# A change to a kernel

A Trainium2 kernel in raw Bass. Each change is traced through the code before it is run; then its result is given, and at the end why.

## The inputs

From the reference program:

~~~python
D_MODEL = 1024
BATCH = 1
SEQ = 256
DEPTH = 1
D_MIX = D_MODEL
CONV_CH = D_MIX // 2
CONV_WIDTH = 31
FOX_HEADS = 8
FOX_HEAD_DIM = 64
FOX_WIDTH = FOX_HEADS * FOX_HEAD_DIM
Q_BLOCK = 128
N_MEM = 256
MEM_HEADS = 4
MEM_HEAD_DIM = 128
MEM_INNER = MEM_HEADS * MEM_HEAD_DIM
D_FF = 4 * D_MODEL
EPS = 1e-6
NEG_INF = -1e30
IN_COLS = 2 * CONV_CH + 3 * FOX_WIDTH + FOX_HEADS
N_META = 16
D_MIX_2 = 2 * D_MODEL
SSD_HEAD_DIM = 64
SSD_HEADS = 24
D_SSD = SSD_HEADS * SSD_HEAD_DIM
SSD_GROUPS = 4
SSD_STATE = 128
SSD_CONV = 4
SSD_CHUNK = 128
D_XBC = D_SSD + 2 * SSD_GROUPS * SSD_STATE
D_SC = D_MIX_2 - D_SSD
SC_CONV = 3
D_IN = D_SSD + D_XBC + SSD_HEADS + 3 * D_SC
PEER_HEADS = 8
PEER_KEYS = 128
PEER_EXPERTS = PEER_KEYS * PEER_KEYS
PEER_TOPK = 16
PEER_QDIM = 256
PEER_HALF = PEER_QDIM // 2
PEER_BLOCK = 512
_drawn_inputs = setup_inputs
def setup_inputs(seed=0):
    out = dict(first_inputs(seed))
    for name, value in second_inputs(seed + 1).items():
        if name != "x":
            out[name + "_2"] = value
    return out
def setup_inputs(seed=0):
    import zlib
    import numpy as np
    out = dict(_drawn_inputs(seed))
    spreads = {}
    factors = {'conv_ln_b': 3.039, 'conv_ssd_b_2': 4.47, 'd_skip_2': 4.028, 'g_ffn_2': 3.04}
    for name, (base, spread) in spreads.items():
        noise = np.random.default_rng([zlib.crc32(name.encode()), seed]).standard_normal(out[name].shape)
        drawn = base * np.exp(spread * noise) if base else spread * noise
        out[name] = __import__('jax').numpy.asarray(drawn.astype(out[name].dtype))
    for name, factor in factors.items():
        out[name] = (out[name] * factor).astype(out[name].dtype)
    return out
~~~

## The kernel

This version passes the check below. Parts that the changes do not touch are left out, as marked.

~~~python
from contextlib import ExitStack
import numpy as np
import concourse.bass as bass
from concourse import mybir
P = 128
F32 = mybir.dt.float32
F32R = mybir.dt.float32r
U32 = mybir.dt.uint32
BF16 = mybir.dt.bfloat16
ACT = mybir.ActivationFunctionType
ALU = mybir.AluOpType
AX_X = mybir.AxisListType.X
D = 1024
KT = D // P
T = 256
TT = T // P
EPS = 1e-6
NEG = -1e30
SLOTS = 4
# ... lines 20 to 25 left out
META = 16
# ... lines 27 to 32 left out
SC_T = 4
TM = META + T
# ... lines 35 to 55 left out
COL = {}
# ... lines 57 to 81 left out
        self.eng, self.sem, self.n = eng, sem, 0
# ... lines 83 to 86 left out
    def wait(self, n=None):
        self.eng.wait_ge(self.sem, self.n if n is None else n)
def build(nc, stream, gain_cols, cols, rows, post_gains, x, mem, meta, keys_in, out, h2_spill):
    ctx = ExitStack()
    with ctx:
        def sb(name, shape, dt=F32):
            return ctx.enter_context(nc.sbuf_tensor(name, shape, dt))
        def ps(name, shape):
            return ctx.enter_context(nc.psum_tensor(name, shape, F32))
        def sem(name):
            return ctx.enter_context(nc.semaphore(name))
# ... lines 98 to 101 left out
        X = sb("X", [P, TT, D])
        xh_at = (nc.sbuf_base + 31) // 32 * 32
        xh = sb("xh", [P, KT, TM], F32R)
        xl = sb("xl", [P, KT, TM], F32R)
        ident = sb("ident", [P, P])
        masks_at = (nc.sbuf_base + 31) // 32 * 32
        upper = sb("upper", [P, P])
# ... lines 109 to 114 stand in the diff
        choice_at = (nc.sbuf_base + 31) // 32 * 32
        picks = sb("picks", [P, 3, T])
        numbers = sb("numbers", [P, KEYS])
        arena_at = (nc.sbuf_base + 31) // 32 * 32
        arena = sb("arena", [P, 32 * BLK])
        def at(name, shape, offset, dt=F32, base=None):
            return nc.alloc_sbuf_tensor_at(name, shape, dt, offset=(arena_at if base is None else base) + offset)
        colp = at("colp", [P, N_COLS], 0)
        rowp = at("rowp", [P, N_ROWS], 2304)
        rowg = at("rowg", [P, 3, D], 8768)
# ... lines 125 to 129 left out
        UP = at("UP", [P, CT, CONV_W - 1 + T], 50752)
        CV = at("CV", [P, CT, T], 55328)
        SQ = at("SQ", [P, CT, T], 59424)
        xn = at("xn", [P, 3, D], 63520)
# ... lines 134 to 146 left out
        mlp_act = at("mlp_act", [P, 2, T], 52800)
# ... lines 148 to 153 stand in the diff
        m2h = at("m2h", [P, 16, T], 40576, F32R)
        m2l = at("m2l", [P, 16, T], 56960, F32R)
        XB = at("XB", [P, XBC_T, 3 + TM], 79904)
        XS = at("XS", [P, XBC_T, TM], 102432)
        XT = at("XT", [P, 3, D_SSD], 79904)
        BN = at("BN", [P, 2, 4 * P], 98336)
        XDT = at("XDT", [P, TT, D_SSD], 40576)
        XDD = at("XDD", [P, D_SSD], 56960)
        XDM = at("XDM", [META, D_SSD], 63104)
# ... lines 163 to 190 left out
        peer_ah = at("peer_ah", [P, 2, T], 0, F32R, base=x_at)
        peer_al = at("peer_al", [P, 2, T], 2048, F32R, base=x_at)
        fin_x = at("fin_x", [P, TT, D], 0)
        fin_g = at("fin_g", [P, D], 8192)
        fin_t = at("fin_t", [P, TT, D], 12288)
        fin_j = at("fin_j", [P, TT, D], 20480)
        Y = ps("Y", [P, TT, D])
        AO = ps("AO", [P, 2, 512])
        M = ps("M", [P, 2, 512])
# ... lines 200 to 203 left out
        landed = [sem(f"landed{s}") for s in range(SLOTS)]
        split_hi, split_lo = sem("split_hi"), sem("split_lo")
        w_used = sem("w_used")
        a_free = sem("a_free")
        x_in, mem_in, par_in, row_in = [sem(f"x_in{j}") for j in range(TT)], sem("mem_in"), sem("par_in"), sem("row_in")
        gain_in, rowg_in, y_half = sem("gain_in"), sem("rowg_in"), sem("y_half")
# ... lines 210 to 212 left out
        thin_prod, thin_out = sem("thin_prod"), sem("thin_out")
# ... lines 214 to 220 stand in the diff
        conv_pad = sem("conv_pad")
# ... lines 222 to 228 left out
        post_ss, post_rstd, post_y, x_ready = sem("post_ss"), sem("post_rstd"), sem("post_y"), sem("x_ready")
# ... lines 230 to 249 left out
        ln_var, ln_rstd, fin_rstd = sem("ln_var"), sem("ln_rstd"), sem("fin_rstd")
        fin_in, fin_ss, fin_y, stored = sem("fin_in"), sem("fin_ss"), sem("fin_y"), sem("stored")
        LAST = {k: STREAM[k] + n for k, n in (("qk", 8), ("ag", 8), ("v", 4), ("mk", 4), ("mv", 4), ("wout", 8),
# ... lines 253 to 269 left out
        def down_block(b0, c, n):
# ... lines 271 to 297 stand in the diff
        groups += [("mem", h, 0) for h in range(MEM_H)]
        def members(g):
            kind, n, m = groups[g]
            if kind == "first":
# ... lines 302 to 305 left out
        def peaks(g, first, i=None):
# ... lines 307 to 365 left out
        def _(act):
            step = Steps(act, act_step)
            act.dma_start(gain[:, :], gain_cols).then_inc(gain_in, 16)
            def split(b0, j, i=0):
# ... lines 370 to 372 left out
                if not (type(i) is int and 4 * i + b < 4):
                    act.wait_ge(w_used, i * 4 + (b - 3))
# ... lines 375 to 378 left out
            def mem_scale():
                for k, (src, r, c) in enumerate(pieces()):
                    nc.scalar.activation(xn[0:r, k, :], src, ACT.Square,
                                         accum_out=stat[0:r, k:k + 1]).then_inc(norm_ss, 1)
# ... lines 383 to 386 left out
            def mem_part(k, q):
                _, r, c = pieces()[k]
                g = 2 * k + q
                act.wait_ge(norm_turned, g + 1)
                for i in range(4):
                    kt = 4 * q + i
# ... lines 393 to 414 stand in the diff
                if func is ACT.Copy and type(scale) is float and scale == 1.0:
# ... lines 416 to 428 stand in the diff
                act.wait_ge(thin_prod, i + 1)
                nc.scalar.copy(thin_t[0:width, 0:n], M[0:width, 1, 0:n]).then_inc(thin_out, 1)
# ... lines 431 to 438 left out
            for j in range(8):
# ... lines 440 to 443 left out
                if j == 2:
# ... lines 445 to 447 left out
                    nc.scalar.activation(stat[:, 32:48], stat[:, 32:48], ACT.Ln, bias=1.0).then_inc(f_ln, 1)
# ... lines 449 to 470 left out
            for s in range(8):
# ... lines 472 to 475 left out
                if s == 7:
# ... lines 477 to 481 left out
                    nc.scalar.activation(SQ[:, :, :], CV[:, :, :], ACT.Square).then_inc(ln_sq, 1)
# ... lines 483 to 489 left out
            nc.scalar.activation(UP[:, 0, 0:T], UP[:, 0, 0:T], ACT.Sqrt).then_inc(ln_rstd, 1)
            split(STREAM["wout"] + 4, 1)
            act.wait_ge(ln_y, 1)
            for c in range(CT + 1):
                if c < CT:
                    nc.scalar.activation(SQ[:, c, :], CV[:, c, :], ACT.Silu,
                                         bias=colp[:, COL["ln_b"] + c:COL["ln_b"] + c + 1],
                                         scale=colp[:, COL["ln_g"] + c:COL["ln_g"] + c + 1]).then_inc(ln_silu, 1)
                if c:
                    act.wait_ge(ln_silu, c)
                    nc.scalar.copy(mixh[:, c - 1, :], SQ[:, c - 1, :]).then_inc(ln_hi, 1)
# ... lines 501 to 521 stand in the diff
                split(STREAM["mq"] + 4, j)
                if j:
                    exponents(g0 + j - 1)
            evac("mq", 3, MQ[:, 3, :], scale=-MEM_D ** -0.5)
# ... lines 526 to 535 left out
            turned_back(g0 + 3)
# ... lines 537 to 543 stand in the diff
                def hidden(s, i):
                    b = b0 if type(i) is int and i + s == 0 else b0 + 2 * s - 1
                    act.wait_ge(w_used, i * 4 + (b + 1))
                    nc.scalar.activation(hid[:, s, :], AO[:, s, 0:T], func).then_inc(a_free, 1)
                def high(s, i):
                    act.wait_ge(hid_prod, i * 2 + (base + s + 1))
                    nc.scalar.copy(ah[:, s, :], act_[:, s, :]).then_inc(hid_hi, 1)
# ... lines 551 to 563 left out
                for s in range(2):
# ... lines 565 to 567 left out
                    high(s, i)
# ... lines 569 to 577 stand in the diff
                split(STREAM["xbc"] + 4, j)
# ... lines 579 to 581 left out
            step(nc.scalar.activation(dtz[0:META, 1, 0:24], dtz[0:META, 1, 0:24], ACT.Exp))
# ... lines 583 to 586 left out
            nc.scalar.activation(dtz[0:META, 1, 0:24], dtz[0:META, 1, 0:24], ACT.Ln, bias=1.0).then_inc(dt_ln, 1)
            nc.scalar.activation(dtz[:, 1, 24:72], dtz[:, 1, 24:72], ACT.Ln, bias=1.0).then_inc(dt_ln, 1)
# ... lines 589 to 658 left out
            for j in range(14):
                split(STREAM["wout2"] + 4, j)
                for k in range(6):
                    if TURN_AT[k] == j:
                        c, q = divmod(k, 3)
# ... lines 664 to 670 stand in the diff
                nc.scalar.copy(SCO[:, :, hs, :], M[:, hs % 2, 0:T].rearrange("p (j k) -> p j k", j=TT))\
# ... lines 672 to 678 left out
            def hidden(c, b, s, i=0):
                act.wait_ge(w_used, i * 4 + (b + 1))
# ... lines 681 to 742 left out
            def second(c, s, i, slot):
                act.wait_ge(w_used, c + (TAIL - 1 - (type(c) is int and c == 0)))
# ... lines 745 to 747 left out
            for w in range((KEYS - PAIRED) // WIN):
# ... lines 749 to 756 left out
                if ends[1]:
                    for s in range(4):
                        c = 4 * (g1 - 1) + s
# ... lines 760 to 773 stand in the diff
            def split(b0, j, i=0):
                b = b0 + j
                dve.wait_ge(split_hi, i * 4 + (b + 1))
                s = b % SLOTS
                nc.vector.tensor_tensor(wl[:, s, :], raw[:, s, :], wh[:, s, :].bitcast(F32), ALU.subtract)\
                    .then_inc(split_lo, 1)
# ... lines 780 to 782 left out
            def mem_part(k, q):
                _, r, c = pieces()[k]
                g = 2 * k + q
                dve.wait_ge(norm_hi, g + 1)
                for i in range(4):
                    kt = 4 * q + i
                    ins = nc.vector.scalar_tensor_tensor(
                        out=ml[:, kt, c:c + r], in0=M[:, g % 2, P * i:P * i + r],
# ... lines 791 to 827 stand in the diff
            dve.wait_ge(thin_hi, 1)
            nc.vector.tensor_tensor(thin_l[:, :], colp[:, COL["w_f"]:COL["w_f"] + THIN], thin_h[:, :].bitcast(F32),
                                    ALU.subtract).then_inc(thin_lo, 1)
# ... lines 831 to 836 left out
            def conv(k):
                w, c = taps[k]
                src = UP[:, c, w:w + T]
                if w == 0:
                    dve.wait_ge(conv_pad, c + 2)
                    nc.vector.tensor_scalar(CV[:, c, :], src, col("conv_w", c * CONV_W), col("conv_b", c),
                                            ALU.mult, ALU.add).then_inc(conv_step, 1)
# ... lines 844 to 931 left out
            nc.vector.scalar_tensor_tensor(out=CV[:, :, :], in0=AO[:, 0, 0:T][:, None, :].to_broadcast([P, CT, T]),
                                           scalar=-1.0 / CONV_CH, in1=CV[:, :, :], op0=ALU.mult,
                                           op1=ALU.add).then_inc(ln_xc, 1)
# ... lines 935 to 938 left out
            nc.vector.tensor_scalar(v, AO[:, 1, 0:T], 1.0 / CONV_CH, EPS, ALU.mult, ALU.add).then_inc(ln_var, 1)
# ... lines 940 to 945 left out
            for c in range(CT):
                dve.wait_ge(ln_hi, c + 1)
                nc.vector.tensor_tensor(mixl[:, c, :], SQ[:, c, :], mixh[:, c, :].bitcast(F32), ALU.subtract)\
                    .then_inc(ln_lo, 1)
# ... lines 950 to 964 stand in the diff
            g0 = FOX_GROUPS
# ... lines 966 to 971 left out
            split(STREAM["mq"] + 4, 3)
# ... lines 973 to 979 stand in the diff
            values_low(g0 + 2)
# ... lines 981 to 983 left out
            norm(3)
# ... lines 985 to 990 left out
            def mlp(name, n, hid, act_, ah, al, func, free_base, base):
# ... lines 992 to 1011 left out
                for s in range(2):
# ... lines 1013 to 1017 left out
# ... lines 1018 to 1024 stand in the diff
# ... lines 1025 to 1219 left out
            for j in range(14):
# ... lines 1221 to 1223 left out
                for k in range(6):
                    if TURN_AT[k] == j:
                        c, q = divmod(k, 3)
                        dve.wait_ge(y_hi, k + 1)
                        nc.vector.tensor_tensor(m2l[:, 4 * q:4 * q + 4, P * c:P * c + P],
# ... lines 1229 to 1240 stand in the diff
                return [(SCO[:, j, hs, :], V16[:, j, hs, :], I16[:, j, hs, :]) for j in range(TT)]
# ... lines 1242 to 1246 left out
            for j in range(17):
                hs = j - 1
                if hs >= 0:
                    dve.wait_ge(s_out, hs + 1)
                    for vals, top, pos in lists(hs):
                        first = step(nc.vector.max(top[:, 0:8], vals))
                if hs >= 1:
                    find_second(hs - 1, seen)
                if hs >= 0:
                    step.wait(first)
# ... lines 1257 to 1392 left out
            for w in range((KEYS - PAIRED) // WIN):
# ... lines 1394 to 1403 left out
                if ends[1]:
                    for s in range(4):
# ... lines 1406 to 1418 stand in the diff
            nc.gpsimd.memset(ones[:, :], 1.0).then_inc(consts, 1)
            nc.gpsimd.memset(ident[:, :], 0.0).then_inc(consts, 1)
# ... lines 1421 to 1433 left out
            def inverse_root(dst, src, n, done):
                step(nc.gpsimd.tensor_scalar(dst, src, 1.0 / n, EPS, ALU.mult, ALU.add))
# ... lines 1436 to 1452 stand in the diff
                inverse_root(stat[:, 8 + k:9 + k], stat[:, k:k + 1], D, norm_rstd)
# ... lines 1454 to 1456 left out
            for n, (j, m) in enumerate(((0, later), (1, ones), (1, later))):
                nc.gpsimd.tensor_tensor(DEC[:, :, n, :], zf[:, j, :][:, :, None].to_broadcast([P, FOX_H, P]),
                                        m[:, None, :].to_broadcast([P, FOX_H, P]), ALU.mult).then_inc(dec_done, 1)
            for p in range(3):
# ... lines 1461 to 1467 stand in the diff
                r, o, dst = (META, 96, XDM) if c == 0 else (P, 48, XDD)
                nc.gpsimd.tensor_tensor(dst[0:r, :].rearrange("p (h d) -> p h d", h=SSD_H),
# ... lines 1470 to 1509 left out
            group_norm(0)
# ... lines 1511 to 1526 stand in the diff
                return nc.tensor.matmul(o, a, b, start=start, stop=stop)
            def wide(name, j, rh, rl, n, i=0):
# ... lines 1529 to 1531 left out
                pe.wait_ge(split_lo, i * 4 + (b + 1))
                if not (type(i) is int and 4 * i + e < 2):
                    pe.wait_ge(a_free, i * 4 + (e - 1))
                wide_products(s, e % 2, rh, rl, n).then_inc(w_used, 1)
# ... lines 1536 to 1544 left out
            def flat(s, outs, ah, al, offs, first, last):
                for j in range(len(outs)):
                    for n, o in enumerate(offs):
                        mm(outs[j][n], ah[j], wh[:, s, o:o + 512], first, False)
                        mm(outs[j][n], ah[j], wl[:, s, o:o + 512], False, False)
                        ins = mm(outs[j][n], al[j], wh[:, s, o:o + 512], False, last)
                return ins
            Y4 = [[Y[:, j, 0:512], Y[:, j, 512:1024]] for j in range(TT)]
            def flat_stage(name, kts, ah, al, ready):
                for i, kt in enumerate(kts[:-2]):
# ... lines 1555 to 1557 left out
                    flat(b % SLOTS, Y4, [ah[:, kt, P * j:P * j + P] for j in range(TT)],
                         [al[:, kt, P * j:P * j + P] for j in range(TT)], (0, 512), i == 0, False)\
                        .then_inc(w_used, 1)
                m = len(kts) - 2
                last_two(name, lambda i: ah[:, kts[m + i], :], lambda i: al[:, kts[m + i], :], lambda i: ready(m + i))
            def half_block(b0, half, ah, al, c0, k):
                pe.wait_ge(split_lo, b0 + k + 1)
                for q in range(2):
                    kt = 2 * k + q
# ... lines 1567 to 1570 left out
                ins.then_inc(w_used, 1)
            def mem_part(k, q):
                _, r, _ = pieces()[k]
# ... lines 1574 to 1577 left out
                for i in range(4):
                    kt = 4 * q + i
# ... lines 1580 to 1604 stand in the diff
                    ins = mm(o, l, xh[:, kt, 0:cols], False, kt == KT - 1)
# ... lines 1606 to 1623 stand in the diff
                    e = slice(at + width * kt, at + width * kt + width)
                    mm(o, thin_h[:, e], xh[:, kt, 0:n], kt == 0, False)
                    mm(o, thin_l[:, e], xh[:, kt, 0:n], False, False)
                    ins = mm(o, thin_h[:, e], xl[:, kt, 0:n], False, kt == KT - 1)
# ... lines 1628 to 1747 left out
            def mlp(name, n, ah, al, base):
                b0 = STREAM[name]
                def up(s, i, bank):
                    b = b0 + 2 * s - 1
                    pe.wait_ge(split_lo, i * 4 + (b + 1))
                    pe.wait_ge(a_free, i * 2 + (A_BASE[name] + s - 1))
                    wide_products(b % SLOTS, bank, xh, xl, T).then_inc(w_used, 1)
                def down(b, s, i, first, last):
                    pe.wait_ge(split_lo, i * 4 + (b + 1))
                    pe.wait_ge(hid_lo, i * 2 + (base + s + 1))
                    flat(b % SLOTS, Y4, [ah[:, s, P * j:P * j + P] for j in range(TT)],
                         [al[:, s, P * j:P * j + P] for j in range(TT)], (0, 512), first, last).then_inc(w_used, 1)
# ... lines 1760 to 1763 left out
                with pe.Fori(1, n // 2 - 1) as i:
                    for s in range(2):
                        up(s + 1, i, (s + 1) % 2)
# ... lines 1767 to 1773 stand in the diff
            pe.wait_ge(a_free, A_BASE["xbc"])
            norm(4)
            first_wide(4, TM)
            wide("xbc", 1, xh, xl, TM)
# ... lines 1778 to 1788 left out
            a1, a2, a0 = dtz[:, 3, 24:48], dtz[:, 3, 48:72], dtz[0:META, 3, 0:24]
            mm(M[:, 1, 0:24], upper[:, :], a1, True, True)
            mm(M[:, 1, 24:48], upper[:, :], a2, True, True)
            mm(M[:, 1, 48:72], later[:, :], a1, True, True)
# ... lines 1793 to 1799 stand in the diff
                if n >= len(turned):
                    return
                _, r, t0, q = turned[n]
# ... lines 1803 to 1815 left out
            def sc_wide(n):
                b = STREAM["sc"] + n
                pe.wait_ge(split_lo, b + 1)
# ... lines 1819 to 1978 left out
            def down(n, b, s, i, first, last):
                pe.wait_ge(split_lo, i * 4 + (b + 1))
                pe.wait_ge(hid_lo, n + (FF_CHUNKS + 1))
                flat(b % SLOTS, Y4, [peer_ah[:, s, P * j:P * j + P] for j in range(TT)],
                     [peer_al[:, s, P * j:P * j + P] for j in range(TT)], (0, 512), first, last).then_inc(w_used, 1)
# ... lines 1984 to 1994 left out
                    down(i * 4 + (PAIRED + s), TAIL + s, s % 2, i, False, False)
# ... lines 1996 to 2008 stand in the diff
    from concourse.bass_utils import run_bass_kernel_spmd as _run
    a = {k: np.asarray(v) for k, v in inputs.items()}
    def wide_blocks(w):
        return w.reshape(KT, P, -1, P).transpose(2, 1, 0, 3).reshape(-1, P, BLK)
# ... lines 2013 to 2067 left out
~~~

## The check

Each version is built for the chip and then run in the instruction-level simulator with its race detector on. The run must end, and the outputs must be finite and agree with the reference within bounds. A version can fail by a data race, a semaphore race, a deadlock, NaN or inf, wrong values, a read of memory that it has not written, or a refusal by the build. The simulator fills memory that was never written with NaN and refuses most reads of bytes that still belong to an earlier tile. The race detector takes semaphore waits and drains, with what follows from them, as order. Queue order serves between TensorE's matmuls and transposes, except in the row-tile case below; on another engine it does not order a compute instruction's write after an earlier compute instruction's read, whatever the distance. It also counts as data races, when nothing orders them, two engines on one PSUM bank and 32-partition quadrant, reads included; two matmuls from different row tiles of one tiling mode into one bank and quadrant; and two Pool instructions in which different Q7 cores both read or both write the same 16 partitions, the cores being counted from each operand's start partition. A wait on an engine's compute instruction covers its earlier compute instructions. Most reads of SBUF or PSUM bytes last written under another tensor's name are refused, padding included.

## Change 1, to the kernel above

~~~diff
--- before.py
+++ after.py
@@ -109,6 +109,7 @@
         later = sb("later", [P, P])
         ones = sb("ones", [P, P])
         neg_half = sb("neg_half", [P, 1])
+        eps = sb("eps", [P, 4])
         ranks = sb("ranks", [P, 2, TOPK], BF16)
         gain = sb("gain", [P, GAINS * KT])
         stat = sb("stat", [P, 48])
@@ -148,6 +149,7 @@
         mlp_ah = at("mlp_ah", [P, 2, T], 54848, F32R)
         mlp_al = at("mlp_al", [P, 2, T], 56896, F32R)
         metax = at("metax", [META, D], 126976)
+        junk = at("junk", [P, D], 75808)
         SCX = at("SCX", [P, 3 * SC_T, TM], 8768)
         SP = at("SP", [P, SC_T, 2 + TM], 21824)
         Z = at("Z", [P, TT, D_SSD], 28288)
@@ -214,7 +216,12 @@
         vec_step, act_step, pool_step = sem("vec_step"), sem("act_step"), sem("pool_step")
         norm_ss, norm_rstd, norm_scaled = sem("norm_ss"), sem("norm_rstd"), sem("norm_scaled")
         norm_turned, norm_hi, norm_lo = sem("norm_turned"), sem("norm_hi"), sem("norm_lo")
-        tile_ss, tile_rstd, tile_scaled = sem("tile_ss"), sem("tile_rstd"), sem("tile_scaled")
+        eps_in, half_rows = sem("eps_in"), sem("half_rows")
+        tile_ss, tile_eps, tile_root = sem("tile_ss"), sem("tile_eps"), sem("tile_root")
+        tile_rstd, tile_scaled = sem("tile_rstd"), sem("tile_scaled")
+        meta_ss, meta_rstd, meta_scaled = sem("meta_ss"), sem("meta_rstd"), sem("meta_scaled")
+        meta_turned, meta_hi, meta_lo = sem("meta_turned"), sem("meta_hi"), sem("meta_lo")
+        post_eps, post_root, fin_eps, fin_root = (sem(n) for n in ("post_eps", "post_root", "fin_eps", "fin_root"))
         tile_turned, tile_hi, tile_lo = sem("tile_turned"), sem("tile_hi"), sem("tile_lo")
         first_rows = sem("first_rows")
         v_out, f_prod, mv_out = sem("v_out"), sem("f_prod"), sem("mv_out")
@@ -271,27 +278,18 @@
             return b0 + 2 * c + 2 if c < n - 1 else b0 + 2 * n - 1
         def pieces():
             return [(memx[:, j, :], P, j * P) for j in range(TT)]
-        TILES = {0: (0, 1), 2: (0, 1), 3: (0, 1), 4: (2, 0, 1), 5: (0, 1)}
-        TILE_BASE = {}
-        n_tiles = 0
-        for n in (0, 2, 3, 4, 5):
-            TILE_BASE[n] = n_tiles
-            n_tiles += len(TILES[n])
-        SCALED = {}
-        for n, k in ((0, 0), (0, 1), (2, 0), (2, 1), (4, 2), (3, 0), (3, 1), (4, 0), (4, 1), (5, 0), (5, 1)):
-            SCALED[n, k] = len(SCALED) + 1
+        NORMS = (0, 2, 3, 4, 5)
+        HALVES = (slice(0, D // 2), slice(D // 2, D))
         FIRST = {0: "ag", 2: "mq", 3: "mlp", 4: "xbc", 5: "wq"}
         STAGE_BEFORE = {2: "wout", 3: "mo", 4: "mlp", 5: "wout2"}
-        def tile(n, k):
-            if k == 2:
-                return metax[:, :], META, 0
-            return X[:, k, :], P, P * k + (META if n == 4 else 0)
-        def turn_bank(n, i, k):
-            if k == 2:
-                return M[:, i // 4, P * (i % 4):P * (i % 4) + P]
+        def turn_bank(n, i):
             e = A_BASE[FIRST[n]] % 2
             return [AO[:, e, :], AO[:, 1 - e, :], M[:, 0, :], M[:, 1, :], Y[:, 0, 0:512], Y[:, 0, 512:],
-                    Y[:, 1, 0:512], Y[:, 1, 512:]][i][:, 0:P]
+                    Y[:, 1, 0:512], Y[:, 1, 512:]][i]
+        def meta_bank(i):
+            return M[:, i // 4, P * (i % 4):P * (i % 4) + META]
+        def token_cols(n):
+            return slice(META, META + T) if n == 4 else slice(0, T)
         groups = [("first", 0, 0), ("second", 0, 0), ("second", 0, 1),
                   ("first", 1, 0), ("second", 1, 0), ("second", 1, 1)]
         FOX_GROUPS = len(groups)
@@ -393,22 +391,39 @@
                     ins = nc.scalar.activation(mh[:, kt, c:c + r], M[:, g % 2, P * i:P * i + r], ACT.Copy,
                                                scale=gain[:, KT + kt:KT + kt + 1])
                 ins.then_inc(norm_hi, 1)
-            def tile_square(n, k):
-                src, r, _ = tile(n, k)
-                nc.scalar.activation(xn[0:r, k, :], src, ACT.Square,
-                                     accum_out=stat[0:r, k:k + 1]).then_inc(tile_ss, 1)
-            def tile_high(n, k):
-                _, r, c = tile(n, k)
+            def tile_squares(n, ready):
+                q = NORMS.index(n)
+                ready(0)
+                nc.scalar.activation(junk[:, :], X[:, 0, :], ACT.Square, scale=D ** -0.5,
+                                     accum_out=stat[:, 0:1]).then_inc(tile_ss, 1)
+                act.wait_ge(tile_ss, 3 * q + 1)
+                nc.scalar.activation(stat[:, 8:9], stat[:, 0:1], ACT.Sqrt, bias=eps[:, 0:1]).then_inc(tile_root, 1)
+                for m, h in enumerate(HALVES):
+                    ready(1 + m)
+                    nc.scalar.activation(junk[:, h], X[:, 1, h], ACT.Square, scale=D ** -0.5,
+                                         accum_out=stat[:, 1 + 2 * m:2 + 2 * m]).then_inc(tile_ss, 1)
+                act.wait_ge(tile_ss, 3 * q + 3)
+                act.wait_ge(tile_eps, q + 1)
+                nc.scalar.activation(stat[:, 9:10], stat[:, 3:4], ACT.Sqrt, bias=stat[:, 11:12]).then_inc(tile_root, 1)
+            def tile_high(n):
                 for i in range(KT):
-                    act.wait_ge(tile_turned, KT * (TILE_BASE[n] + TILES[n].index(k)) + (KT if k == 2 else i + 1))
-                    nc.scalar.activation(xh[:, i, c:c + r], turn_bank(n, i, k)[:, 0:r], ACT.Copy,
+                    act.wait_ge(tile_turned, KT * NORMS.index(n) + i + 1)
+                    nc.scalar.activation(xh[:, i, token_cols(n)], turn_bank(n, i)[:, 0:T], ACT.Copy,
                                          scale=gain[:, n * KT + i:n * KT + i + 1]).then_inc(tile_hi, 1)
             def norm(n, ready):
-                for k in range(TT):
-                    ready(k)
-                    tile_square(n, k)
-                for k in range(TT):
-                    tile_high(n, k)
+                tile_squares(n, ready)
+                tile_high(n)
+            def meta_square():
+                nc.scalar.activation(xn[0:META, 2, :], metax[:, :], ACT.Square,
+                                     accum_out=stat[0:META, 2:3]).then_inc(meta_ss, 1)
+            def meta_high():
+                act.wait_ge(meta_turned, 1)
+                for i in range(KT):
+                    ins = nc.scalar.activation(xh[:, i, 0:META], meta_bank(i), ACT.Copy,
+                                               scale=gain[:, 4 * KT + i:4 * KT + i + 1])
+                ins.then_inc(meta_hi, 1)
+            def root_table():
+                nc.scalar.activation(eps[:, 1:2], eps[:, 0:1], ACT.Sqrt)
             def evac(name, j, dest, n=T, scale=1.0, i=0, func=ACT.Copy):
                 e = A_BASE[name] + j
                 act.wait_ge(w_used, i * 4 + (STREAM[name] + j + 1))
@@ -416,13 +431,12 @@
                     nc.scalar.copy(dest, AO[:, e % 2, 0:n]).then_inc(a_free, 1)
                 else:
                     nc.scalar.activation(dest, AO[:, e % 2, 0:n], func, scale=scale).then_inc(a_free, 1)
-            for k in range(TT):
-                act.wait_ge(x_in[k], 16)
-                tile_square(0, k)
+            act.wait_ge(eps_in, 1)
+            root_table()
+            tile_squares(0, lambda m: act.wait_ge(x_in[min(m, 1)], 16))
             act.wait_ge(gain_in, 16)
             split(0, 0)
-            tile_high(0, 0)
-            tile_high(0, 1)
+            tile_high(0)
             for j in range(1, SLOTS):
                 split(0, j)
             def thin_copy(i, width, n):
@@ -501,21 +515,33 @@
             for j in range(2, 6):
                 split(STREAM["wout"] + 4, j)
             def post(p):
-                for j in range(TT):
-                    if j == 0:
-                        act.wait_ge(first_rows, p + 1)
-                    else:
-                        act.wait_ge(w_used, LAST[STAGE_BEFORE[p + 2]])
-                    nc.scalar.activation(xn[:, j, :], Y[:, j, :], ACT.Square,
-                                         accum_out=stat[:, 4 + j:5 + j]).then_inc(post_ss, 1)
+                root_table()
+                def square(k, m, c):
+                    h = HALVES[m]
+                    nc.scalar.activation(junk[:, h], Y[:, k, h], ACT.Square, scale=D ** -0.5, accum_out=c)\
+                        .then_inc(post_ss, 1)
+                act.wait_ge(first_rows, p + 1)
+                square(0, 1, stat[:, 4:5])
+                act.wait_ge(post_y, 4 * p + 1)
+                square(0, 0, eps[:, 2:3])
+                act.wait_ge(post_ss, 4 * p + 2)
+                act.wait_ge(post_eps, 2 * p + 1)
+                nc.scalar.activation(stat[:, 12:13], eps[:, 2:3], ACT.Sqrt, bias=stat[:, 15:16]).then_inc(post_root, 1)
+                act.wait_ge(half_rows, p + 1)
+                square(1, 0, stat[:, 5:6])
+                act.wait_ge(w_used, LAST[STAGE_BEFORE[p + 2]])
+                square(1, 1, stat[:, 6:7])
+                act.wait_ge(post_ss, 4 * p + 4)
+                act.wait_ge(post_eps, 2 * p + 2)
+                nc.scalar.activation(stat[:, 13:14], stat[:, 6:7], ACT.Sqrt, bias=stat[:, 7:8]).then_inc(post_root, 1)
             def held_back(name):
                 for b in (LAST[name] - 2, LAST[name] - 1):
                     split(b + 4, 0)
             post(0)
-            norm(2, lambda k: act.wait_ge(x_ready, k + 1))
+            norm(2, lambda m: act.wait_ge(x_ready, 0 + m + 1))
             held_back("wout")
             act.wait_ge(meta_in, 16)
-            tile_square(4, 2)
+            meta_square()
             g0 = FOX_GROUPS
             for j in range(3):
                 evac("mq", j, MQ[:, j, :], scale=-MEM_D ** -0.5)
@@ -537,7 +563,7 @@
             values_high(g0 + 3)
             split(STREAM["mo"] + 4, 1)
             post(1)
-            norm(3, lambda k: act.wait_ge(x_ready, 2 + k + 1))
+            norm(3, lambda m: act.wait_ge(x_ready, 3 + m + 1))
             held_back("mo")
             def mlp(name, n, hid, act_, ah, func, base):
                 b0 = STREAM[name]
@@ -569,9 +595,9 @@
                     if s == 0:
                         split(b0 + 2 * c + 4, 0)
             mlp("mlp", FF_CHUNKS, mlp_hid, mlp_act, mlp_ah, ACT.Copy, 0)
-            tile_high(4, 2)
+            meta_high()
             post(2)
-            norm(4, lambda k: act.wait_ge(x_ready, 4 + k + 1))
+            norm(4, lambda m: act.wait_ge(x_ready, 6 + m + 1))
             held_back("mlp")
             for j in range(4):
                 evac("xbc", j, XB[:, j, 3:], TM)
@@ -664,7 +690,8 @@
                         act.wait_ge(y_turn, k + 1)
                         nc.scalar.copy(m2h[:, 4 * q:4 * q + 4, P * c:P * c + P],
                                        M[:, k % 2, :].rearrange("p (k t) -> p k t", k=4)).then_inc(y_hi, 1)
-            norm(5, lambda k: act.wait_ge(x_ready, 6 + k + 1))
+            root_table()
+            norm(5, lambda m: act.wait_ge(x_ready, 9 + m + 1))
             held_back("wout2")
             def score_out(hs):
                 act.wait_ge(s_prod, hs + 1)
@@ -760,14 +787,25 @@
                         second(c, s, g1 - 1, c + PAIRED - AHEAD)
                 if w + PAIRED // WIN + 2 < WINDOWS:
                     gates_in(w + PAIRED // WIN + 2)
-            for j in range(TT):
-                act.wait_ge(fin_y, j + 1)
-                nc.scalar.activation(fin_j[:, j, :], fin_t[:, j, :], ACT.Square,
-                                     accum_out=stat[:, 4 + j:5 + j]).then_inc(fin_ss, 1)
-            for j in range(TT):
-                act.wait_ge(fin_y, 2 + j + 1)
-                act.dma_start(out[:, j, :], fin_x[:, j, :]).then_inc(stored, 16)
-            act.wait_ge(stored, 32)
+            root_table()
+            act.wait_ge(fin_y, 1)
+            nc.scalar.activation(fin_j[:, 0, :], fin_t[:, 0, :], ACT.Square, scale=D ** -0.5,
+                                 accum_out=stat[:, 4:5]).then_inc(fin_ss, 1)
+            act.wait_ge(fin_ss, 1)
+            nc.scalar.activation(stat[:, 12:13], stat[:, 4:5], ACT.Sqrt, bias=eps[:, 0:1]).then_inc(fin_root, 1)
+            for m, h in enumerate(HALVES):
+                act.wait_ge(fin_y, 2 + m)
+                nc.scalar.activation(fin_j[:, 1, h], fin_t[:, 1, h], ACT.Square, scale=D ** -0.5,
+                                     accum_out=stat[:, 5 + m:6 + m]).then_inc(fin_ss, 1)
+            act.wait_ge(fin_ss, 3)
+            act.wait_ge(fin_eps, 1)
+            nc.scalar.activation(stat[:, 13:14], stat[:, 6:7], ACT.Sqrt, bias=stat[:, 7:8]).then_inc(fin_root, 1)
+            act.wait_ge(fin_y, 4)
+            act.dma_start(out[:, 0, :], fin_x[:, 0, :]).then_inc(stored, 16)
+            for m, h in enumerate(HALVES):
+                act.wait_ge(fin_y, 5 + m)
+                act.dma_start(out[:, 1, h], fin_x[:, 1, h]).then_inc(stored, 16)
+            act.wait_ge(stored, 48)
         @block.vector
         def _(dve):
             step = Steps(dve, vec_step)
@@ -791,37 +829,50 @@
                         scalar=gain[:, KT + kt:KT + kt + 1],
                         in1=mh[:, kt, c:c + r].bitcast(F32), op0=ALU.mult, op1=ALU.subtract)
                 ins.then_inc(norm_lo, 1)
+            def inverse(c, done):
+                return nc.vector.reciprocal(stat[:, c:c + 1], stat[:, c:c + 1]).then_inc(done, 1)
             def tile_scale(n, k):
-                src, r, _ = tile(n, k)
-                dve.wait_ge(tile_rstd, SCALED[n, k])
-                nc.vector.tensor_scalar(xn[0:r, k, :], src, stat[0:r, 8 + k:9 + k], None, ALU.mult)\
-                    .then_inc(tile_scaled, 1)
-            def tile_low(n, k, first=0, last=KT):
-                _, r, c = tile(n, k)
-                for i in range(first, last):
-                    dve.wait_ge(tile_hi, KT * (TILE_BASE[n] + TILES[n].index(k)) + (KT if k == 2 else i + 1))
+                q = NORMS.index(n)
+                dve.wait_ge(tile_root, 2 * q + k + 1)
+                inverse(8 + k, tile_rstd)
+                dve.wait_ge(tile_rstd, 2 * q + k + 1)
+                for h in HALVES if k else (slice(0, D),):
+                    nc.vector.tensor_scalar(xn[:, k, h], X[:, k, h], stat[:, 8 + k:9 + k], None, ALU.mult)\
+                        .then_inc(tile_scaled, 1)
+            def tile_low(n):
+                for i in range(KT):
+                    dve.wait_ge(tile_hi, KT * NORMS.index(n) + i + 1)
                     nc.vector.scalar_tensor_tensor(
-                        out=xl[:, i, c:c + r], in0=turn_bank(n, i, k)[:, 0:r],
+                        out=xl[:, i, token_cols(n)], in0=turn_bank(n, i)[:, 0:T],
                         scalar=gain[:, n * KT + i:n * KT + i + 1],
-                        in1=xh[:, i, c:c + r].bitcast(F32), op0=ALU.mult, op1=ALU.subtract).then_inc(tile_lo, 1)
+                        in1=xh[:, i, token_cols(n)].bitcast(F32), op0=ALU.mult, op1=ALU.subtract).then_inc(tile_lo, 1)
             def norm(n):
                 tile_scale(n, 0)
-                tile_low(n, 0, 0, 2)
                 tile_scale(n, 1)
-                tile_low(n, 0, 2, KT)
-                tile_low(n, 1)
+                tile_low(n)
+            def meta_scale():
+                dve.wait_ge(meta_rstd, 1)
+                nc.vector.tensor_scalar(xn[0:META, 2, :], metax[:, :], stat[0:META, 10:11], None, ALU.mult)\
+                    .then_inc(meta_scaled, 1)
+            def meta_low():
+                dve.wait_ge(meta_hi, 1)
+                for i in range(KT):
+                    ins = nc.vector.scalar_tensor_tensor(
+                        out=xl[:, i, 0:META], in0=meta_bank(i), scalar=gain[:, 4 * KT + i:4 * KT + i + 1],
+                        in1=xh[:, i, 0:META].bitcast(F32), op0=ALU.mult, op1=ALU.subtract)
+                ins.then_inc(meta_lo, 1)
             def held_back(name):
                 for b in (LAST[name] - 2, LAST[name] - 1):
                     split(b + 4, 0)
             def col(name, k):
                 return colp[:, COL[name] + k:COL[name] + k + 1]
+            nc.vector.memset(eps[:, 0:1], EPS).then_inc(eps_in, 1)
             nc.vector.memset(UP[:, :, 0:CONV_W - 1], 0.0).then_inc(conv_pad, 1)
             dve.wait_ge(gain_in, 16)
             tile_scale(0, 0)
             tile_scale(0, 1)
             split(0, 0)
-            tile_low(0, 0)
-            tile_low(0, 1)
+            tile_low(0)
             for j in range(1, SLOTS):
                 split(0, j)
             dve.wait_ge(par_in, 16)
@@ -950,15 +1001,32 @@
             for j in range(2, 6):
                 split(STREAM["wout"] + 4, j)
             def post(p):
+                def weighed_rows(k, h):
+                    nc.vector.tensor_tensor(xn[:, k, h], Y[:, k, h], rowg[:, p, h], ALU.mult).then_inc(post_y, 1)
+                def add_rows(k, h):
+                    nc.vector.scalar_tensor_tensor(out=X[:, k, h], in0=xn[:, k, h], scalar=stat[:, 12 + k:13 + k],
+                                                   in1=X[:, k, h], op0=ALU.mult, op1=ALU.add).then_inc(x_ready, 1)
                 if p == 0:
                     dve.wait_ge(rowg_in, 48)
-                for j in range(TT):
-                    dve.wait_ge(post_rstd, 2 * p + j + 1)
-                    nc.vector.scalar_tensor_tensor(out=xn[:, j, :], in0=Y[:, j, :], scalar=stat[:, 12 + j:13 + j],
-                                                   in1=rowg[:, p, :], op0=ALU.mult, op1=ALU.mult)\
-                        .then_inc(post_y, 1)
-                    dve.wait_ge(post_y, 2 * p + j + 1)
-                    nc.vector.tensor_tensor(X[:, j, :], X[:, j, :], xn[:, j, :], ALU.add).then_inc(x_ready, 1)
+                dve.wait_ge(first_rows, p + 1)
+                weighed_rows(0, HALVES[0])
+                dve.wait_ge(post_ss, 4 * p + 1)
+                weighed_rows(0, HALVES[1])
+                dve.wait_ge(post_root, 2 * p + 1)
+                inverse(12, post_rstd)
+                dve.wait_ge(post_rstd, 2 * p + 1)
+                dve.wait_ge(post_y, 4 * p + 2)
+                add_rows(0, slice(0, D))
+                dve.wait_ge(post_ss, 4 * p + 3)
+                weighed_rows(1, HALVES[0])
+                dve.wait_ge(post_ss, 4 * p + 4)
+                weighed_rows(1, HALVES[1])
+                dve.wait_ge(post_root, 2 * p + 2)
+                inverse(13, post_rstd)
+                dve.wait_ge(post_rstd, 2 * p + 2)
+                dve.wait_ge(post_y, 4 * p + 4)
+                for h in HALVES:
+                    add_rows(1, h)
             post(0)
             norm(2)
             held_back("wout")
@@ -973,7 +1041,7 @@
             peak(g0 + 3)
             probabilities(g0 + 2)
             values_low(g0)
-            tile_scale(4, 2)
+            meta_scale()
             values_low(g0 + 1)
             probabilities(g0 + 3)
             split(STREAM["mo"] + 4, 0)
@@ -1018,7 +1086,7 @@
                     if s == 0:
                         split(down_block(b0, c - 1, n) + 4, 0)
             mlp("mlp", FF_CHUNKS, mlp_hid, mlp_act, mlp_ah, mlp_al, squared_relu, A_BASE["mlp"], 0)
-            tile_low(4, 2)
+            meta_low()
             post(2)
             norm(4)
             held_back("mlp")
@@ -1229,12 +1297,14 @@
                                                 M[:, k % 2, :].rearrange("p (k t) -> p k t", k=4),
                                                 m2h[:, 4 * q:4 * q + 4, P * c:P * c + P].bitcast(F32),
                                                 ALU.subtract).then_inc(y_lo, 1)
-            for j in range(TT):
-                if j == 0:
-                    dve.wait_ge(first_rows, 4)
+            dve.wait_ge(first_rows, 4)
+            nc.vector.tensor_tensor(X[:, 0, :], X[:, 0, :], Y[:, 0, :], ALU.add).then_inc(x_ready, 1)
+            for m, h in enumerate(HALVES):
+                if m == 0:
+                    dve.wait_ge(half_rows, 4)
                 else:
                     dve.wait_ge(w_used, LAST["wout2"])
-                nc.vector.tensor_tensor(X[:, j, :], X[:, j, :], Y[:, j, :], ALU.add).then_inc(x_ready, 1)
+                nc.vector.tensor_tensor(X[:, 1, h], X[:, 1, h], Y[:, 1, h], ALU.add).then_inc(x_ready, 1)
             norm(5)
             held_back("wout2")
             def lists(hs):
@@ -1406,13 +1476,19 @@
                         c = 4 * (g1 - 1) + s
                         second(c, s, g1 - 1, c + PAIRED - AHEAD, v)
             dve.wait_ge(fin_in, 32)
-            for j in range(TT):
-                dve.wait_ge(y_half, j + 1)
-                nc.vector.tensor_tensor(fin_t[:, j, :], fin_x[:, j, :], Y[:, j, :], ALU.add).then_inc(fin_y, 1)
-            for j in range(TT):
-                dve.wait_ge(fin_rstd, j + 1)
-                nc.vector.scalar_tensor_tensor(out=fin_x[:, j, :], in0=fin_t[:, j, :], scalar=stat[:, 12 + j:13 + j],
-                                               in1=fin_g[:, :], op0=ALU.mult, op1=ALU.mult).then_inc(fin_y, 1)
+            dve.wait_ge(y_half, 1)
+            nc.vector.tensor_tensor(fin_t[:, 0, :], fin_x[:, 0, :], Y[:, 0, :], ALU.add).then_inc(fin_y, 1)
+            for m, h in enumerate(HALVES):
+                dve.wait_ge(y_half, 2 + m)
+                nc.vector.tensor_tensor(fin_t[:, 1, h], fin_x[:, 1, h], Y[:, 1, h], ALU.add).then_inc(fin_y, 1)
+            for k in range(TT):
+                dve.wait_ge(fin_root, k + 1)
+                inverse(12 + k, fin_rstd)
+                dve.wait_ge(fin_rstd, k + 1)
+                for h in HALVES if k else (slice(0, D),):
+                    nc.vector.scalar_tensor_tensor(out=fin_x[:, k, h], in0=fin_t[:, k, h],
+                                                   scalar=stat[:, 12 + k:13 + k], in1=fin_g[:, h],
+                                                   op0=ALU.mult, op1=ALU.mult).then_inc(fin_y, 1)
         @block.gpsimd
         def _(pool):
             step = Steps(pool, pool_step)
@@ -1436,17 +1512,15 @@
                 step.wait()
                 nc.gpsimd.tensor_tensor(dst, dst, neg_half[0:dst.shape[0], :].to_broadcast(list(dst.shape)), ALU.pow)\
                     .then_inc(done, 1)
-            def tile_root(n, k):
-                _, r, _ = tile(n, k)
-                pool.wait_ge(tile_ss, SCALED[n, k])
-                inverse_root(stat[0:r, 8 + k:9 + k], stat[0:r, k:k + 1], D, tile_rstd)
+            def with_eps(dst, src, done):
+                nc.gpsimd.tensor_scalar(stat[:, dst:dst + 1], stat[:, src:src + 1], EPS, None, ALU.add).then_inc(done, 1)
             def norm(n):
-                for k in range(TT):
-                    tile_root(n, k)
+                pool.wait_ge(tile_ss, 3 * NORMS.index(n) + 2)
+                with_eps(11, 1, tile_eps)
             def post(p):
-                for j in range(TT):
-                    pool.wait_ge(post_ss, 2 * p + j + 1)
-                    inverse_root(stat[:, 12 + j:13 + j], stat[:, 4 + j:5 + j], D, post_rstd)
+                for k, (dst, src) in enumerate(((15, 4), (7, 5))):
+                    pool.wait_ge(post_ss, 4 * p + 2 * k + 1)
+                    with_eps(dst, src, post_eps)
             norm(0)
             for k in range(TT):
                 pool.wait_ge(norm_ss, k + 1)
@@ -1461,7 +1535,8 @@
                 post(p)
                 norm(2 + p)
                 if p == 0:
-                    tile_root(4, 2)
+                    pool.wait_ge(meta_ss, 1)
+                    inverse_root(stat[0:META, 10:11], stat[0:META, 2:3], D, meta_rstd)
             def bc(t, r, w=SSD_D):
                 return t[:, :, None].to_broadcast([r, SSD_H, w])
             def spread_xdd(c):
@@ -1511,16 +1586,15 @@
             group_norm(1)
             pool.wait_ge(w_used, LAST["wout2"])
             pool.dma_start(keys[:, :, :], keys_in).then_inc(keys_land, 16)
-            pool.wait_ge(x_ready, 8)
+            pool.wait_ge(x_ready, 12)
             pool.dma_start(h2_spill, X[:, :, :]).then_inc(spilled, 16)
             norm(5)
             pool.wait_ge(spilled, 16)
-            pool.wait_ge(tile_scaled, n_tiles)
+            pool.wait_ge(tile_scaled, 3 * len(NORMS))
             nc.gpsimd.iota(numbers[:, :], [[1, KEYS]], base=0, channel_multiplier=0,
                            allow_small_or_imprecise_dtypes=True).then_inc(numbered, 1)
-            for j in range(TT):
-                pool.wait_ge(fin_ss, j + 1)
-                inverse_root(stat[:, 12 + j:13 + j], stat[:, 4 + j:5 + j], D, fin_rstd)
+            pool.wait_ge(fin_ss, 2)
+            with_eps(7, 5, fin_eps)
         @block.tensor
         def _(pe):
             def mm(o, a, b, start, stop):
@@ -1580,25 +1654,28 @@
                     ins = nc.tensor.transpose(M[:, g % 2, P * i:P * i + r], xn[0:r, k, P * kt:P * kt + P],
                                               ident[0:r, 0:r])
                 ins.then_inc(norm_turned, 1)
-            def tile_turn(n, k):
-                _, r, _ = tile(n, k)
-                t = TILE_BASE[n] + TILES[n].index(k)
-                pe.wait_ge(tile_scaled, SCALED[n, k])
+            def norm(n):
+                q = NORMS.index(n)
+                for k in range(TT):
+                    for i in range(KT):
+                        if i % (KT // 2) == 0:
+                            pe.wait_ge(tile_scaled, 3 * q + 1 + (0 if k == 0 else 1 + 2 * i // KT))
+                        ins = nc.tensor.transpose(turn_bank(n, i)[:, P * k:P * k + P], xn[:, k, P * i:P * i + P],
+                                                  ident[:, :])
+                        if k:
+                            ins.then_inc(tile_turned, 1)
+            def meta_turn():
+                pe.wait_ge(meta_scaled, 1)
                 for i in range(KT):
-                    if k == 1 or (n == 4 and k == 0):
-                        pe.wait_ge(tile_lo, KT * (t - 1) + (i + 1 if k == 1 else KT))
-                    nc.tensor.transpose(turn_bank(n, i, k)[:, 0:r], xn[0:r, k, P * i:P * i + P],
-                                        ident[0:r, 0:r]).then_inc(tile_turned, 1)
-            def norm(n):
-                tile_turn(n, 0)
-                tile_turn(n, 1)
+                    ins = nc.tensor.transpose(meta_bank(i), xn[0:META, 2, P * i:P * i + P], ident[0:META, 0:META])
+                ins.then_inc(meta_turned, 1)
             def first_wide(n, cols):
                 name = FIRST[n]
                 s, e = STREAM[name] % SLOTS, A_BASE[name] % 2
                 pe.wait_ge(split_lo, STREAM[name] + 1)
                 o = AO[:, e, 0:cols]
                 for kt in range(KT):
-                    pe.wait_ge(tile_lo, KT * (TILE_BASE[n] + len(TILES[n]) - 1) + kt + 1)
+                    pe.wait_ge(tile_lo, KT * NORMS.index(n) + kt + 1)
                     h, l = wh[:, s, P * kt:P * kt + P], wl[:, s, P * kt:P * kt + P]
                     mm(o, h, xh[:, kt, 0:cols], kt == 0, False)
                     mm(o, h, xl[:, kt, 0:cols], False, False)
@@ -1606,18 +1683,20 @@
                 ins.then_inc(w_used, 1)
             def last_two(name, ah, al, ready=None):
                 blocks = (LAST[name] - 2, LAST[name] - 1)
-                for j in range(TT):
+                for n, b in enumerate(blocks):
+                    pe.wait_ge(split_lo, b + 1)
+                    if ready:
+                        ready(n)
+                    ins = flat(b % SLOTS, [Y4[0]], [ah(n)[:, 0:P]], [al(n)[:, 0:P]], (0, 512), False, n == 1)
+                ins.then_inc(first_rows, 1)
+                for half in range(2):
                     for n, b in enumerate(blocks):
-                        if j == 0:
-                            pe.wait_ge(split_lo, b + 1)
-                            if ready:
-                                ready(n)
-                        ins = flat(b % SLOTS, [Y4[j]], [ah(n)[:, P * j:P * j + P]], [al(n)[:, P * j:P * j + P]],
-                                   (0, 512), False, n == 1)
-                        if j == 1:
+                        ins = flat(b % SLOTS, [[Y4[1][half]]], [ah(n)[:, P:2 * P]], [al(n)[:, P:2 * P]], (512 * half,),
+                                   False, n == 1)
+                        if half:
                             ins.then_inc(w_used, 1)
-                    if j == 0:
-                        ins.then_inc(first_rows, 1)
+                    if half == 0:
+                        ins.then_inc(half_rows, 1)
             def thin(at, width, n):
                 o = M[0:width, 1, 0:n]
                 for kt in range(KT):
@@ -1767,7 +1846,7 @@
                         down(b0 + 2 + 2 * s, s, i, False, False)
                 i = n // 2 - 1
                 up(1, i, 1)
-                tile_turn(4, 2)
+                meta_turn()
                 last_two(name, lambda k: ah[:, k, :], lambda k: al[:, k, :],
                          lambda k: pe.wait_ge(hid_lo, base + n - 1 + k))
             mlp("mlp", FF_CHUNKS, mlp_ah, mlp_al, 0)
@@ -1793,7 +1872,7 @@
             mm(M[:, 1, 72:96], ones[:, :], a1, True, True)
             mm(M[0:META, 1, 96:120], later[0:META, 0:META], a0, True, True).then_inc(ac_prod, 1)
             xbc_groups(3, XBC_T // 4)
-            pe.wait_ge(x_ready, 6)
+            pe.wait_ge(x_ready, 9)
             pe.wait_ge(ac_exp, 2)
             turned = turned_tiles()
             def turn(n):
@@ -1996,13 +2075,13 @@
             i = (KEYS - PAIRED) // 4 - 1
             for s in range(2):
                 down(KEYS - 4 + s, TAIL + s, s, i, False, False)
-            for j in range(TT):
+            for j, halves in ((0, (0, 1)), (1, (0,)), (1, (1,))):
                 for s in range(2):
                     b = N_BLOCKS - 2 + s
                     pe.wait_ge(split_lo, b + 1)
                     pe.wait_ge(hid_lo, KEYS - 1 + s + FF_CHUNKS)
-                    ins = flat(b % SLOTS, [Y4[j]], [peer_ah[:, s, P * j:P * j + P]],
-                               [peer_al[:, s, P * j:P * j + P]], (0, 512), False, s == 1)
+                    ins = flat(b % SLOTS, [[Y4[j][h] for h in halves]], [peer_ah[:, s, P * j:P * j + P]],
+                               [peer_al[:, s, P * j:P * j + P]], [512 * h for h in halves], False, s == 1)
                 ins.then_inc(y_half, 1)
 def kernel(**inputs):
     import concourse.bacc as _bacc
~~~

### Trace

**Step 1. Hunks in order.**
- Allocations: `eps` [P,4] in SBUF; `junk` [P,D] at arena byte 75808.
- Semaphores: `eps_in`, `half_rows`, `tile_eps`, `tile_root`, `meta_*`, `post_eps`, `post_root`, `fin_eps`, `fin_root`.
- Helpers: `NORMS`, `HALVES`, `turn_bank(n, i)` as a whole bank, `meta_bank`, `token_cols` replace `TILES`, `TILE_BASE`, `SCALED`.
- ACT: squares into `junk`, Sqrt into `stat` 8, 9, 12, 13; `post` by half rows; three output DMAs.
- DVE: reciprocals, `weighed_rows`, `add_rows`, halves of `xn`, `X` and `fin_x`.
- Pool: `with_eps` into `stat` 11, 15, 7; root by power kept for memory and meta rows.
- PE: `norm` puts both token tiles in one bank; `last_two` and the final blocks split row 1 by half.

**Step 2. Space and `junk`.** `xn` is 3·1024·4 = 12288 bytes at 63520, ending at 75808. `junk` is 4096 bytes, ending at 79904, where `XB` and `XT` begin. `m2l` ends at 56960 + 16384 = 73344. No printed view crosses `junk`; placements on lines 134 to 146 and 163 to 190 are left out. `junk` is never read, but a live neighbour there could matter.
For SBUF, the printed large items are arena 131072 (if `BLK` is 1024; `metax` ends exactly at 131072), `X` 8192, `xh` and `xl` 17408, four squares 2048, `picks` 3072 and `numbers` 512. The weight buffers are left out, so no total can be formed; growth outside the arena is one small `eps`.

**Step 3. `eps`: who writes it first?** DVE: `nc.vector.memset(eps[:, 0:1], EPS).then_inc(eps_in, 1)`. ACT: `act.wait_ge(eps_in, 1)` before `root_table()`. Column 1 is written by each `root_table`, and ACT passes waits on later ACT instructions between calls, such as `tile_ss` 3q+3. Column 2 is the accumulator of `square(0, 0, eps[:, 2:3])`, read after `post_ss` 4p+2. Nothing unwritten is read.

**Step 4. Norm counts.** Each norm gives `tile_ss` 3, `tile_root` 2, `tile_rstd` 2, `tile_scaled` 3, `tile_turned` 8, `tile_hi` 8 and `tile_lo` 8.
For q = 0, ACT squares row 0 (1), waits 1, and writes `stat` 8; halves go to `stat` 1 and 3 (`1 + 2 * m`). Pool waits 2 and writes `stat` 11 = `stat` 1 + EPS; ACT waits `tile_ss` 3 and `tile_eps` 1, then takes sqrt(`stat` 3 + `stat` 11). The scale 1/32 squared gives the mean, so the value is right.
PE: k=0 waits 3q+1; k=1, i=0 waits 3q+2; at i=4, `1 + 2 * i // KT` is 2, so 3q+3. For q=2 these are 7, 8, 9, and for q=4 they are 13, 14, 15. Pool's final wait `3 * len(NORMS)` is 15. All agree.

**Step 5. Can `stat` columns be overwritten while read?** Memory rows also use `stat` 0 and 1 and roots 8 and 9. ACT has passed `tile_eps` before leaving the squares, so Pool's read of column 1 is over. DVE's read of 8 and 9 leads to `tile_scaled`, `tile_turned`, ACT, `norm_ss`, then Pool's write. Meta uses 2 and 10 alone. In `post`, Pool's reads of 4 and 5 end before `post_eps`, for which ACT waits ahead of the next round. The in-place reciprocals wait for `tile_root` or `post_root`, and their readers wait for `tile_rstd` or `post_rstd`. Other uses of columns 3, 6, 7, 11 and 15 are not visible.

**Step 6. Banks in `norm`.** PE fills columns 0:128 of eight banks, then 128:256, and raises `tile_turned` only for k=1. ACT reads bank i after q·8+i+1; DVE reads it after `tile_hi` i+1. PE is by then on later banks. `first_wide` rewrites AO[e], which is turn bank 0, after the first `tile_lo`, when both readers have finished.
Is it safe that k=0 writes Y and M early? `tile_scale(n, 0)` follows all of DVE's `post`, whose last Y read waited for `post_ss` 4p+4, so ACT's Y reads are over too. For n=4 the removed `tile_lo` wait protected M: DVE runs `meta_low()` before `post(2)` and `norm(4)`, and `meta_low` waits `meta_hi`. Thus `tile_scaled` 10 covers both M readers.
Transposes sharing a bank accumulate nothing; the PSUM page of the Trainium skill says `first_mm` clears bits and not data, so the first half survives the second transpose.

**Step 7. Banks in `post`, p=0.** `first_rows` 1: ACT reads Y bank 1, DVE reads bank 0. ACT waits `post_y` 1 before bank 0; DVE waits `post_ss` 1 before bank 1. PE is on Y banks 2 and 3. At `half_rows` 1 ACT reads bank 2 and PE is on 3; DVE waits `post_ss` 3. ACT reads bank 3 after `w_used`, and DVE waits `post_ss` 4. No two engines meet, and no cyclic wait arises: ACT's first square needs only PE.
The sums check: `stat` 4 + EPS in 15 plus `eps` 2; `stat` 5 + EPS in 7 plus `stat` 6.

**Step 8. Same-engine hazards.** `junk` halves are rewritten only after `post_ss` 4p+2, or after `tile_ss` 3q+1. Does `tile_scale` overwrite `xn` that `add_rows` still reads on DVE? Its `tile_root` comes from ACT behind `x_ready`: row 1 needs 3p+3, which covers both `add_rows(1, h)`. The next `weighed_rows` waits `first_rows`, after PE's transposes. For n=5 `xn` overlaps `m2l`, but DVE has waited `LAST["wout2"]` first.

**Step 9. `x_ready` and `last_two`.** Three increments per stage: 1–3, 4–6, 7–9, 10–12. ACT bases 0, 3, 6, 9, PE 9 and Pool 12 fit. `last_two` gives `first_rows` once, `half_rows` once, and two `w_used` in half 1, as before. `flat` receives `[[Y4[1][half]]]` with offset `(512 * half,)`, so indices and columns match and `first` stays False.

**Step 10. Meta path.** Square, `meta_ss`, Pool root into `stat` 10, `meta_scale`, `meta_turn` after the last `up`, then `meta_high` and `meta_low`. `xh[:, i, 0:META]` is rewritten after `meta_turned`, which follows every PE read of norm 3's `xh`. Xbc's reads wait on norm 4's `tile_lo`, later on DVE than `meta_low`.

**Step 11. Tail.** `y_half` reaches 3 and DVE waits 1, 2, 3. `fin_y` runs 1–3 for sums and 4–6 for results; ACT's waits match. `fin_ss` 2 gives Pool `stat` 5, and `fin_eps` gates the second root. The in-place rewrite of `fin_x` waits `fin_root`, which lies behind `fin_y` of the reads. Three DMAs give 48, and only the full count is waited for.

**Step 12. Weighing.** Every printed count, bank handover and reuse closes. What remains is unseen: neighbours of `junk`, other uses of the new `stat` columns, and old counts on lines left out. The riskiest access is PE's early write of M in `norm(4)`, closed by `meta_low()` standing before `norm(4)` on DVE with `dve.wait_ge(meta_hi, 1)`. The forecast is that the version passes.

Verdict before the run: it passes the check (chance of passing: 83 in 100).

### Result

The version passed the check. It also gave the right result on a Trainium2 chip.

## Why change 1 passed

A near version failed with a data race:

~~~text
PsumBankConflict: PSUM bank conflict (core 0): Activation READ(Y) and the earlier DVE READ(Y) both use PSUM bank 0, partitions 0-31, and nothing orders them: the earlier instruction is DVE instruction #236 and engine Activation is only synchronized with DVE instructions through #233.
Prior Instruction I-3171 : DVE TensorTensor wait:S[first_rows]>=1 out=[dt.float32@xn_60_set:[[3072, 128], [1, 1024]]] in=[dt.float32@Y_set:[[2048, 128], [1, 1024]], dt.float32@rowg_51_set:[[3072, 128], [1, 1024]]] op=AluOpType.mult  update:S[post_y]++1
[cut]
~~~

From that version to this one (the hunks that bear on the fault; 6 others are left out):

~~~diff
--- before.py
+++ after.py
@@ -517,18 +517,21 @@
             def post(p):
                 root_table()
+                def square(k, m, c):
+                    h = HALVES[m]
+                    nc.scalar.activation(junk[:, h], Y[:, k, h], ACT.Square, scale=D ** -0.5, accum_out=c)\
+                        .then_inc(post_ss, 1)
                 act.wait_ge(first_rows, p + 1)
-                nc.scalar.activation(junk[:, :], Y[:, 0, :], ACT.Square, scale=D ** -0.5,
-                                     accum_out=stat[:, 4:5]).then_inc(post_ss, 1)
-                act.wait_ge(post_ss, 3 * p + 1)
-                nc.scalar.activation(stat[:, 12:13], stat[:, 4:5], ACT.Sqrt, bias=eps[:, :]).then_inc(post_root, 1)
-                for m, h in enumerate(HALVES):
-                    if m == 0:
-                        act.wait_ge(half_rows, p + 1)
-                    else:
-                        act.wait_ge(w_used, LAST[STAGE_BEFORE[p + 2]])
-                    nc.scalar.activation(junk[:, h], Y[:, 1, h], ACT.Square, scale=D ** -0.5,
-                                         accum_out=stat[:, 5 + m:6 + m]).then_inc(post_ss, 1)
-                act.wait_ge(post_ss, 3 * p + 3)
-                act.wait_ge(post_eps, p + 1)
+                square(0, 1, stat[:, 4:5])
+                act.wait_ge(post_y, 4 * p + 1)
+                square(0, 0, eps[:, 2:3])
+                act.wait_ge(post_ss, 4 * p + 2)
+                act.wait_ge(post_eps, 2 * p + 1)
+                nc.scalar.activation(stat[:, 12:13], eps[:, 2:3], ACT.Sqrt, bias=stat[:, 15:16]).then_inc(post_root, 1)
+                act.wait_ge(half_rows, p + 1)
+                square(1, 0, stat[:, 5:6])
+                act.wait_ge(w_used, LAST[STAGE_BEFORE[p + 2]])
+                square(1, 1, stat[:, 6:7])
+                act.wait_ge(post_ss, 4 * p + 4)
+                act.wait_ge(post_eps, 2 * p + 2)
                 nc.scalar.activation(stat[:, 13:14], stat[:, 6:7], ACT.Sqrt, bias=stat[:, 7:8]).then_inc(post_root, 1)
             def held_back(name):
@@ -1007,18 +1010,20 @@
                     dve.wait_ge(rowg_in, 48)
                 dve.wait_ge(first_rows, p + 1)
-                weighed_rows(0, slice(0, D))
+                weighed_rows(0, HALVES[0])
+                dve.wait_ge(post_ss, 4 * p + 1)
+                weighed_rows(0, HALVES[1])
                 dve.wait_ge(post_root, 2 * p + 1)
                 inverse(12, post_rstd)
                 dve.wait_ge(post_rstd, 2 * p + 1)
-                dve.wait_ge(post_y, 3 * p + 1)
+                dve.wait_ge(post_y, 4 * p + 2)
                 add_rows(0, slice(0, D))
-                dve.wait_ge(half_rows, p + 1)
+                dve.wait_ge(post_ss, 4 * p + 3)
                 weighed_rows(1, HALVES[0])
-                dve.wait_ge(w_used, LAST[STAGE_BEFORE[p + 2]])
+                dve.wait_ge(post_ss, 4 * p + 4)
                 weighed_rows(1, HALVES[1])
                 dve.wait_ge(post_root, 2 * p + 2)
                 inverse(13, post_rstd)
                 dve.wait_ge(post_rstd, 2 * p + 2)
-                dve.wait_ge(post_y, 3 * p + 3)
+                dve.wait_ge(post_y, 4 * p + 4)
                 for h in HALVES:
                     add_rows(1, h)
~~~

The easiest place to break is `post`, where Activation squares row 0 of `Y` while Vector weighs it, both released by `first_rows`. The deciding rule comes from the message and the PSUM skill page: two engines on one PSUM bank and 32-partition quadrant need an order, reads included.

The near version ran `weighed_rows(0, slice(0, D))` on Vector. Its Activation square read `Y[:, 0, :]` after the same `first_rows` wait. The message names Vector I-3171, 1024 wide and released by `first_rows`, and bank 0. It gives no id for the Activation read, which is likely that square.

This version splits the row. Activation takes `square(0, 1, stat[:, 4:5])` while Vector takes `weighed_rows(0, HALVES[0])`, so the banks differ. Then they swap: `act.wait_ge(post_y, 4 * p + 1)` and `dve.wait_ge(post_ss, 4 * p + 1)`. Row 1 is handed over by `post_ss` at `4 * p + 3` and `4 * p + 4`.

Before change 1, Vector read row `j` only after `dve.wait_ge(post_rstd, 2 * p + j + 1)`, which followed the square through Pool.

The skill page reports read against read on one bank and quadrant as `PSUM_COLLISION` on the chip. The near version on a chip is not run.

The trace in hindsight. Step 7 decided it: it walked the `post` banks and found the swap through `post_y` 1 and `post_ss` 1, then `post_ss` 3 and 4. Step 12 named the early write of M in `norm(4)` as riskiest; the near version's run failed at the `Y` reads that step 7 closed.

Step 2 left the neighbours of `junk`, and step 5 other uses of the `stat` columns, to left-out lines; step 5's order for roots 8 and 9 also needs the unprinted place of the `mem_scale` call. The pass settles these for the check, and the chip gave the right result.

To carry over. When a change lets two engines read the same PSUM rows after one shared semaphore, check each bank and quadrant for an order between the two reads. Splitting by bank so that the two engines start on different banks and then swap needs an order in both directions, here a swap wait each way.
